# A change to a kernel

A Trainium2 kernel in raw Bass. Each change is traced through the code before it is run; then its result is given, and at the end why.

## The inputs

From the reference program:

~~~python
D_MODEL = 1024
BATCH = 1
SEQ = 256
DEPTH = 2
CHUNK = 64
HG_HEADS = 4
HG_DK = 128
HG_W = HG_HEADS * HG_DK
RET_HEADS = 4
RET_DK = 128
RET_DV = 256
RET_QK = RET_HEADS * RET_DK
RET_V = RET_HEADS * RET_DV
ML_HEADS = 4
ML_DK = 128
ML_DV = 256
ML_QK = ML_HEADS * ML_DK
ML_V = ML_HEADS * ML_DV
CONV_W = 4
D_FF = 4 * D_MODEL
EPS = 1e-6
GATE_CAP = 15.0
ROPE_BASE = 10000.0
N_EVEN = (DEPTH + 1) // 2
N_ODD = DEPTH // 2
EVEN_IN = 4 * HG_W + 2 * RET_QK + 2 * RET_V
EVEN_OUT = HG_W + RET_V
ODD_IN = 2 * ML_QK + 2 * ML_V + 2 * ML_HEADS
DEPTH_2 = 1
DN_HEADS = 4
DN_HEAD_DIM = 128
DN_WIDTH = DN_HEADS * DN_HEAD_DIM
DN_CONV = 4
DN_CHUNK = 64
MB_HEADS = 8
MB_HEAD_DIM = 64
MB_WIDTH = MB_HEADS * MB_HEAD_DIM
MB_BLOCK = 256
MB_TOPK = 3
MB_QCHUNK = 32
N_BRANCH = 2
IN_COLS = 4 * DN_WIDTH + 2 * DN_HEADS + 4 * MB_WIDTH + N_BRANCH * D_MODEL
NORM_EPS = 1e-6
_drawn_inputs = setup_inputs
def setup_inputs(seed=0):
    out = dict(first_inputs(seed))
    for name, value in second_inputs(seed + 1).items():
        if name != "x":
            out[name + "_2"] = value
    return out
def setup_inputs(seed=0):
    import zlib
    import numpy as np
    out = dict(_drawn_inputs(seed))
    spreads = {}
    factors = {'hg_lower_bound': 2.918,
     'od_conv_b': 7.428,
     'g_pre_2': 8.0,
     'g_post_2': 8.0,
     'a_log_2': 5.963,
     'dn_norm_g_2': 8.0}
    for name, (base, spread) in spreads.items():
        noise = np.random.default_rng([zlib.crc32(name.encode()), seed]).standard_normal(out[name].shape)
        drawn = base * np.exp(spread * noise) if base else spread * noise
        out[name] = jnp.asarray(drawn.astype(out[name].dtype))
    for name, factor in factors.items():
        out[name] = (out[name] * factor).astype(out[name].dtype)
    return out
~~~

## The kernel

This version passes the check below. Parts that the changes do not touch are left out, as marked.

~~~python
from contextlib import ExitStack
import numpy as np
import concourse.bass as bass
import concourse.mybir as mybir
from concourse.alu_op_type import AluOpType as ALU
F32 = mybir.dt.float32
F32R = mybir.dt.float32r
BF16 = mybir.dt.bfloat16
ACT = mybir.ActivationFunctionType
AX = mybir.AxisListType.X
P = 128
T = 256
TT = T // P
D = 1024
# ... lines 15 to 23 left out
def plan_tiles():
# ... lines 25 to 57 left out
    feature_major("bk", "w_in", 2056 + 512)
    token_major("bv", "w_in", 2056 + 1024)
    token_major("bz", "w_in", 2056 + 1536)
# ... lines 61 to 88 left out
def plan_lin():
# ... lines 90 to 101 left out
    g += ["n2a0", "n2a1", "dz", "*dk", "dq", "dv", "*drow", "*dbeta", "*dkt", "bq",
          "bk", "*dvt", "bv", "bz", "gd0", "*gate", "gd1", "*dyt", "*bt0", "*bt1", "*bt2",
# ... lines 104 to 107 left out
SPECIAL = {name[1:]: n for n, name in enumerate([g for g in _LIN if g[0] == "*"])}
def level_masks():
    s, t = np.arange(P)[:, None], np.arange(P)[None, :]
    masks = [s == t]
# ... lines 112 to 118 stand in the diff
    ident = np.eye(P, dtype=f)
    ones = np.ones((P, P), f)
    causal = np.concatenate([(s <= t), np.ones((P, P)), (s <= t)], 1).astype(f)
    below = np.where(t <= s, 0.0, NEG)
# ... lines 123 to 128 stand in the diff
    decay = [np.where(w >= 0, np.exp(np.log1p(-2.0 ** (-5 - h)) * np.maximum(w, 0)) * dk ** -0.5, 0.0) for h in range(H)]
    half = dk // 2
    freq = f(10000.0) ** (-np.arange(half, dtype=f) / f(half))
    ang = (np.arange(T, dtype=f)[None, :] * freq[:, None]).astype(f).astype(np.float64)
    cos, sin = np.cos(ang), np.sin(ang)
    even = {"decay": np.concatenate(decay, 1), "cos": np.concatenate([np.tile(cos, (2, 2))], 1),
            "sin": np.concatenate([np.tile(-sin, (1, 2)), np.tile(sin, (1, 2))], 0)}
    return table, {k: v.astype(f) for k, v in even.items()}
def offsets(table):
    at, out = 0, {}
# ... lines 139 to 153 left out
NCOL = _at
ROWS = ["n0post", "n0mpost", "n1post", "n1mpost", "bgate", "gpost"]
O_AT = dict(q=0, k=1024, v=2048, og=4096, w=6144, pt=7680, rows=9216, junk=13568, pre=15616, y=0)
S_AT = dict(k=0, q=1024, v=2048, bq=3072, qg=4096, vb=5120, D=6144, at=7168, X=8192, Y=9216, Pm=10240, am=11264,
# ... lines 158 to 163 stand in the diff
ARENA = 17920
E_AT = dict(qs=0, k=1024, b=2048, D=3072, Z0=4096, Z1=5120, scd=6144, sco=7168, vhg=7680, rq=8704, rk=9728,
            ghg=10752, rv=11776, gret=13824, swap_rq=13824, swap_rk=14848, even=15872, y=0, pt=3072, junk=4608)
LEAD = dict(xs=8192, bias=4096, z=11264, r=17664)
GATE = dict(z=0, src=16, mag=24, e=32, q=40, q2=48, sp=56, sum=64, ealog=72)
# ... lines 169 to 172 left out
def build(nc, weights, cols, rows, const, const_even, masks, x_in, out, stop=None):
    with ExitStack() as ctx:
        def sb(name, shape, dt=F32):
            return ctx.enter_context(nc.sbuf_tensor(name, shape, dt))
        def sem(name):
            return ctx.enter_context(nc.semaphore(name))
        raw_at = -(-nc.sbuf_base // 32) * 32
        raw = sb("raw", [P, RAW, TILE])
        w_lo = nc.alloc_sbuf_tensor_at("w_lo", [P, RAW, TILE], F32R, offset=raw_at)
        w_hi = sb("w_hi", [P, SPLIT, TILE], F32R)
        x = sb("x", [P, TT, D])
        h_both = sb("h_both", [P, 12, 2, T], F32R)
        h_hi, h_lo = h_both[:, :, 0, :], h_both[:, :, 1, :]
        f_hi = sb("f_hi", [P, 2, 4, T], F32R)
        f_lo = sb("f_lo", [P, 2, 4, T], F32R)
        rowbuf = sb("rowbuf", [P, D])
# ... lines 189 to 195 stand in the diff
        arena = sb("arena", [P, ARENA])
        lin = [ctx.enter_context(nc.psum_tensor(f"lin{i}", [P, 1024], F32)) for i in range(2)]
        acc = ctx.enter_context(nc.psum_tensor("acc", [P, 2048], F32))
# ... lines 199 to 202 left out
        def const_of(name, rows_=P):
            return cst[0:rows_, C_AT[name][0]:C_AT[name][1]]
        ident, ones = const_of("ident"), const_of("ones")
        def gate_part(part):
            return part[:, 0, :, :].rearrange("p c t -> p (c t)")
        whole_ones = f_hi[:, 1, 0, 0:P]
        def gate(name, n=8):
# ... lines 210 to 215 stand in the diff
        def low_block(name, i, b, off=0):
            a = S_AT[name] + off + 64 * i
            return arena[64 * b:64 * b + 64, a:a + 64]
        def own_blocks(ap, b, at=None):
            c = 64 * b if at is None else at
            return ap[64 * b:64 * b + 64, :].rearrange("p (n t) -> p n t", n=8)[:, :, c:c + 64]
        def by_tile(ap):
            return ap.rearrange("p (t h) -> p t h", t=TT)
        def ev(name, n=1024, off=0):
            return arena[:, E_AT[name] + off:E_AT[name] + off + n]
# ... lines 226 to 253 left out
        dve_step = sem("dve_step")
# ... lines 255 to 297 left out
        l2_done = sem("l2_done")
        erow_ready = sem("erow_ready")
        kbg_ready = sem("kbg_ready")
# ... lines 301 to 306 stand in the diff
        X_ready = sem("X_ready")
        Y_ready = sem("Y_ready")
        length_ready = sem("length_ready")
# ... lines 310 to 345 left out
            def after(s, n=1):
                seen[s.name] = seen.get(s.name, 0) + n
                eng.wait_ge(s, seen[s.name])
# ... lines 349 to 377 left out
        def _(sp):
# ... lines 379 to 382 left out
            for n in range(1, n_tiles):
# ... lines 384 to 387 left out
                elif n >= RAW:
# ... lines 389 to 399 left out
        def _(pool):
            pool.wait_ge(loaded[1], 16)
            pool.dma_start(msk[:, :], masks).then_inc(s_even, 16)
            pool.dma_start(arena[:, E_AT["even"]:E_AT["even"] + CE_W], const_even).then_inc(s_even, 16)
            for i in range({"even": 1, "mlp0": 2, "odd": 3, "mlp1": 4}.get(stop, 6)):
                if i == 5:
                    for o in range(1, 4):
                        pool.wait_ge(taps_ready, 1 + o)
                        at = S_AT["pre"] + (o - 1) * 1024
                        v, tap = (arena[:, a:a + 1024].rearrange("p (b t) -> p b t", b=4) for a in (S_AT["v"], at))
# ... lines 410 to 426 stand in the diff
                pool.dma_start(rowbuf[:, :], rows[i:i + 1, :].to_broadcast([P, D])).then_inc(s_row, 16)
        @block.tensor
        def _(pe):
# ... lines 430 to 479 left out
            def project_token_major(name, halves=(0, 1), token_tiles=(0, 1), between=None):
                if 0 in halves and 0 in token_tiles:
                    open_pair(name)
                for i in halves:
                    n = FIRST[name] + i
                    hi = high_tile(n)
                    for t in token_tiles:
                        o = pair(name)[:, t * 512:(t + 1) * 512]
                        for k in range(4):
                            w = slice(k * 512, (k + 1) * 512)
                            h = [part[:, t * P:(t + 1) * P] for part in chunk(4 * i + k)]
                            pe.matmul(o, h[0], hi[:, w], start=i == 0 and k == 0, stop=False)
                            pe.matmul(o, h[1], hi[:, w], start=False, stop=False)
                        if between and t == 0:
                            between()
                    lo = low_tile(n)
                    for t in token_tiles:
                        for k in range(4):
                            mm = pe.matmul(pair(name)[:, t * 512:(t + 1) * 512], chunk(4 * i + k)[0][:, t * P:(t + 1) * P],
                                           lo[:, k * 512:(k + 1) * 512], start=False, stop=i == 1 and k == 3)
                    if 1 in token_tiles:
                        mm.then_inc(tile_used, 1)
# ... lines 502 to 538 left out
            def transposes(names, src, first=0, to=None):
                for i, name in enumerate(names):
                    open_pair(name)
                    for c in range(4):
                        for t in range(TT):
                            at = c * T + t * P
                            mm = pe.transpose(pair(name)[:, at:at + P], src(first + 4 * i + c, t), ident)
                    mm.then_inc(lin_special, 1)
                late.extend(((first if to is None else to) + 4 * i, name) for i, name in enumerate(names))
            def turned(t, b, names, done, scaled=False):
# ... lines 549 to 554 left out
                for k in range(4 * b, 4 * b + 4):
                    at = LEAD["xs"] + t * D + k * P
                    src = arena[:, at:at + P] if scaled else x[:, t, k * P:(k + 1) * P]
# ... lines 558 to 721 left out
            def first_projection(name):
# ... lines 723 to 731 left out
                def low(ks):
                    for k in ks:
                        for b in range(2):
                            w = slice(k * 256 + b * P, k * 256 + (b + 1) * P)
                            mm = pe.matmul(pair(name)[:, b * T:(b + 1) * T], w_lo[:, 0, w], h_hi[:, k, :], start=False,
                                           stop=k == DC - 1 and b == 1)
                    return mm
# ... lines 739 to 747 left out
                low(range(4, 8)).then_inc(tile_used, 1)
# ... lines 749 to 857 left out
            def to_columns(which, base, first=0):
                for i, w in enumerate(which):
                    for t in range(TT):
                        at = first + (i * TT + t) * H
                        mm = pe.transpose(acc[:, at:at + H], row(w, base)[:, t * P:(t + 1) * P], ident[0:H, 0:H])
# ... lines 863 to 869 left out
            project_token_major("mv0", (0,), (0,))
            gate_sums()
            project_token_major("mv0", (0,), (1,))
            after(c_gate)
            turned_columns(GATE_ACC["row"], stat[:, 56:64]).then_inc(crow_done, 1)
            project_token_major("mv0", (1,))
            def maximum_columns():
                after(crow_ready)
                for t in range(TT):
                    at = GATE_ACC["m"] + t * H
                    mm = pe.transpose(acc[:, at:at + H], row(8)[:, t * P:(t + 1) * P], ident[0:H, 0:H])
                mm.then_inc(cols_done, 1)
            project_token_major("mv1", (0,), between=maximum_columns)
            after(cols_read)
            columns_as_rows("mrow", [96 + t * H + h for h in range(H) for t in range(TT)])
            project_token_major("mv1", (1,))
# ... lines 886 to 892 left out
            project_token_major("mo0")
# ... lines 894 to 907 left out
            project_token_major("mo1", (0,))
# ... lines 909 to 913 left out
            project_token_major("mo1", (1,), between=first_heads)
# ... lines 915 to 919 left out
            def at(name, n=P, off=0):
                return arena[:, S_AT[name] + off:S_AT[name] + off + n]
            def srow(i):
                return row(i, S_AT["rows"])
            def fill(name, half):
                (project_feature_major if name in ("dk", "dq", "dv", "bq", "bk") else project_token_major)(name, (half,))
            def sum_squares(src):
                after(l2_sq)
                for i in range(8):
                    for b in range(2):
                        mm = pe.matmul(acc[64 * b:64 * b + 64, i:i + 1], at(src, 64, i * P + 64 * b), ones[:, 0:1],
# ... lines 931 to 937 left out
            def head_transposes(name, src):
                open_pair(name)
                for t in range(TT):
                    for h in range(H):
                        i = t * H + h
                        mm = pe.transpose(pair(name)[:, i * P:(i + 1) * P], at(src, P, h * T + t * P), ident)
# ... lines 944 to 953 left out
            fill("dv", 0)
            after(erow_ready)
            to_columns((7, 8, 4, 3), S_AT["rows"], 512)
# ... lines 957 to 973 left out
                k = at("k", P, i * P)
                pe.matmul(acc[:, i * P:(i + 1) * P], k, k, start=True, stop=True)
                mm = pe.matmul(acc[:, 1024 + i * P:1024 + (i + 1) * P], k, at("q", P, i * P), start=True, stop=True)
# ... lines 977 to 1028 stand in the diff
                for part in (f_hi, f_lo):
                    mm = pe.matmul(pair("gate")[:, i * 512:(i + 1) * 512], whole_ones, gate_part(part)[:, i * 512:(i + 1) * 512],
                                   start=part is f_hi, stop=part is f_lo)
            mm.then_inc(lin_special, 1)
            after(Y_ready)
            after(kbg_ready)
            read_out(pe, "dvt")
            for h in range(H):
                pe.matmul(acc[:, h * P:(h + 1) * P], at("Y", P, h * T), at("vb", P, h * P), start=True, stop=True)
                mm = pe.matmul(acc[:, 512 + h * P:512 + (h + 1) * P], at("kbg", P, h * P), at("Y", P, h * T + P), start=True, stop=True)
            mm.then_inc(u_done, 1)
            for h in range(H):
                pe.matmul(acc[:, 1536 + h * P:1536 + (h + 1) * P], at("Y", P, h * T + P), at("vb", P, (H + h) * P),
# ... lines 1042 to 1061 left out
            fill("gd1", 0)
# ... lines 1063 to 1066 left out
            read_out(pe, "bk")
            for g in range(2):
                if g == 1:
                    project_token_major("gd1", (1,), (0,))
                    after(bs_ready)
                for i in range(4):
                    h = 4 * g + i
                    p0 = 64 * (h % 2)
                    q, k = (arena[p0:p0 + 64, S_AT[n] + (h // 2) * T:S_AT[n] + (h // 2 + 1) * T] for n in ("bq", "bk"))
# ... lines 1076 to 1078 left out
            project_token_major("gd1", (1,), (1,))
# ... lines 1080 to 1083 left out
            for g in range(3):
                open_pair(f"bt{g}")
                for i in range(8):
                    mm = pe.transpose(pair(f"bt{g}")[:, i * P:(i + 1) * P], at("s", P, (8 * g + i) * P), ident)
                mm.then_inc(lin_special, 1)
            fill("gm0", 0)
# ... lines 1090 to 1092 left out
            read_out(pe, "bv")
            for h in range(8):
                for t in range(TT):
                    for s in range(t + 1):
                        for b in range(2):
                            o = acc[64 * b:64 * b + 64, t * 512 + h * 64:t * 512 + (h + 1) * 64]
                            mm = pe.matmul(o, at("pt", 64, (3 * h + t + s) * P + 64 * b), at("bv", 64, s * 512 + h * 64),
                                           start=(s == 0), stop=(s == t))
            mm.then_inc(by_done, 1)
            fill("gm0", 1)
            fill("gm1", 0)
# ... lines 1104 to 1106 left out
            fill("gm1", 1)
# ... lines 1108 to 1142 left out
        def _(act):
# ... lines 1144 to 1146 left out
            def link(ins):
                steps[0] += 1
                ins.then_inc(act_step, 1)
                act.wait_ge(act_step, steps[0])
            def split_until(n):
                for j in range(split_next[0], min(n, n_tiles)):
# ... lines 1153 to 1158 left out
                    act.copy(w_hi[:, o % SPLIT, :], raw[:, j % RAW, :]).then_inc(hi_done, 1)
# ... lines 1160 to 1173 left out
            def squares(src, t, c):
                at = 4096 + t * D + c * 512
                act.activation(arena[:, at:at + 512], src, ACT.Square, accum_out=stat[:, 2 * t + c:2 * t + c + 1]).then_inc(ss_ready, 1)
# ... lines 1177 to 1185 left out
            def boundary(name, names, gain, bias=None):
# ... lines 1187 to 1196 left out
                def h_part(t, b):
                    after(xt_done)
                    for k in range(4 * b, 4 * b + 4):
                        src = pair(names[t])[:, k * P:(k + 1) * P]
# ... lines 1201 to 1249 left out
            def gate_rows_out():
                after(gates_done)
                act.copy(arena[0:16, CROSS:CROSS + T], acc[0:16, 1536:1536 + T]).then_inc(gate_rows, 1)
            def all_partitions_out():
                after(rb_done)
                act.copy(arena[:, LEAD["r"]:LEAD["r"] + T], acc[:, 1024:1024 + T]).then_inc(r_ready, 1)
# ... lines 1256 to 1273 left out
            def mlp(l):
# ... lines 1275 to 1278 left out
                for i in range(8):
# ... lines 1280 to 1283 left out
                    if i == 0:
                        after(turned_back)
                        act.copy(r, acc[:, 0:1024]).then_inc(relu_ready, 1)
                    else:
                        for j in range(2):
                            act.wait_ge(tile_used, ORDINAL[FIRST[name] + j] + 1)
                            act.copy(cross(j), part_of_pair(f"{name}.{j}", 1)).then_inc(cross_read, 1)
# ... lines 1291 to 1312 left out
            act.copy(w_hi[:, 0, 1024:2048], raw[:, 0, 1024:2048]).then_inc(hi_done, 1)
# ... lines 1314 to 1322 left out
            def gate_weights(name):
                act.copy(wg_hi, col(name, 0, 64).rearrange("p (k m) -> p k m", k=DC)).then_inc(wg_hi_ready, 1)
# ... lines 1325 to 1338 left out
            def swap_halves(name):
# ... lines 1340 to 1342 left out
                act.copy(to[64:128, :], pair(name)[0:64, :]).then_inc(swap_ready, 1)
# ... lines 1344 to 1406 left out
            def conv_silu(dst, bias=None):
                after(conv_ready)
                silu(dst, bias)
            def silu(dst, bias=None):
                for b in range(4):
                    d = arena[:, dst + b * T:dst + (b + 1) * T]
# ... lines 1413 to 1457 left out
            def at(name, n=1024, off=0):
                return arena[:, S_AT[name] + off:S_AT[name] + off + n]
            def srow(i):
                return row(i, S_AT["rows"])
# ... lines 1462 to 1472 left out
            conv_silu(S_AT["k"])
# ... lines 1474 to 1486 left out
            conv_silu(S_AT["q"])
# ... lines 1488 to 1490 left out
            act.copy(at("qg", 512), acc[:, 512:1024]).then_inc(deg_read, 1)
# ... lines 1492 to 1504 left out
            act.copy(at("beta"), pair("dbeta")[:, :]).then_inc(freed("dbeta"), 1)
# ... lines 1506 to 1510 left out
            taps(3)
            split_until(LAST["dv"] + 4)
            copy_out("bq", at("bq"), splits=False)
# ... lines 1514 to 1523 stand in the diff
            ins.then_inc(freed("dvt"), 1)
            evac = {4: "bv", 6: "bz"}
            for l in range(2, 8):
                if l == 2:
                    split_until(LAST["bq"] + 4)
                    act.wait_ge(qg_ready, 1)
                    copy_out("bk", at("bk"), splits=False)
                else:
# ... lines 1532 to 1540 stand in the diff
                if l == 5:
                    act.copy(whole_ones, ones)
                    act.copy(gate_part(f_hi), ada_acc[:, :, :].rearrange("p i c -> p (i c)")).then_inc(gate_cast, 1)
            copy_out("gd0", at("sig_gd0"), ACT.Sigmoid)
# ... lines 1545 to 1547 left out
            act.copy(at("S", 512), acc[:, 1024:1536]).then_inc(wt_ready, 1)
            load_root()
            after(o_done)
            head_squares(128, S_AT["vb"])
            split_until(LAST["gd0"] + 4)
            to_h(["dyt"], lambda k: col("dnn"), dst=f_hi[:, 1, :, :])
# ... lines 1554 to 1561 left out
            for g in range(3):
                filled(act, f"bt{g}")
                act.copy(at("pt", 1024, g * 1024), pair(f"bt{g}")[:, :]).then_inc(freed(f"bt{g}"), 1)
# ... lines 1565 to 1568 left out
            to_h(["byt"], lambda k: 1.0, dst=f_hi[:, 0, :, :])
# ... lines 1570 to 1578 left out
        def _(dve):
# ... lines 1580 to 1582 left out
            def link(ins):
                steps[0] += 1
                ins.then_inc(dve_step, 1)
                dve.wait_ge(dve_step, steps[0])
            def split_until(n):
                for j in range(split_next[0], min(n, n_tiles)):
                    r = raw[:, j % RAW, :]
                    if is_ada(j):
# ... lines 1591 to 1595 left out
                        for k in range(4):
# ... lines 1597 to 1600 left out
                            elif k < 3:
# ... lines 1602 to 1609 left out
                    dve.tensor_tensor(w_lo[:, j % RAW, :], r, hi.bitcast(F32), ALU.subtract).then_inc(tile_split, 1)
# ... lines 1611 to 1629 left out
            def to_h(names, gain, bias=None, dst=(h_hi, h_lo), first=0):
                for i, name in enumerate(names):
                    for c in range(4):
# ... lines 1633 to 1635 left out
                        src = pair(name)[:, c * T:(c + 1) * T]
                        hi = dst[0][:, k, :].bitcast(F32)
                        lo = dst[1][:, k, :]
                        if bias is None:
                            ins = dve.scalar_tensor_tensor(lo, src, gain(k), hi, ALU.mult, ALU.subtract)
                        else:
                            tmp = arena[:, 4096 + k * T:4096 + (k + 1) * T]
                            link(dve.tensor_scalar(tmp, src, gain(k), bias(k), ALU.mult, ALU.add))
                            ins = dve.tensor_tensor(lo, tmp, hi, ALU.subtract)
# ... lines 1645 to 1661 left out
            def boundary(name, names, gain, bias=None):
# ... lines 1663 to 1675 left out
                def h_part(t, b):
# ... lines 1677 to 1683 left out
                    def src(k):
# ... lines 1685 to 1694 left out
                    dve.tensor_tensor(lo, whole, hi.bitcast(F32), ALU.subtract).then_inc(ht_ready, 1)
# ... lines 1696 to 1770 left out
            def gate_weights(name):
                after(wg_hi_ready)
                w = col(name, 0, 64).rearrange("p (k m) -> p k m", k=DC)
                dve.tensor_tensor(wg_lo, w, wg_hi.bitcast(F32), ALU.subtract).then_inc(wg_ready, 1)
# ... lines 1775 to 1803 left out
            def diffs(l):
                m = (LEVELS + [128])[l - 1]
                if m < 64:
# ... lines 1807 to 1811 left out
                    dve.tensor_tensor(d[:, :, 0, :], edge, b[:, :, 0, :], ALU.subtract).then_inc(diff_ready, 1)
# ... lines 1813 to 1839 left out
            def keep(l):
# ... lines 1841 to 1845 left out
                if l == 7:
# ... lines 1847 to 1849 left out
                    dve.tensor_copy(own_blocks(ev("scd"), 0, 64), upper).then_inc(level_free, 1)
                    return
                src = acc[:, a:a + 512].rearrange("p (n t) -> p n t", n=8)
                msk_l = level_mask(l).rearrange("p (o t) -> p o t", o=1).to_broadcast([P, 8, 64])
                dve.copy_predicated(ev("sco", 512).rearrange("p (n t) -> p n t", n=8), msk_l, src).then_inc(level_free, 1)
# ... lines 1855 to 1861 left out
            def rope(name, dst):
# ... lines 1863 to 1871 left out
                dve.tensor_tensor(ev(dst), ev(dst), swap, ALU.add).then_inc(rope_ready, 1)
# ... lines 1873 to 1897 left out
            def scaled_heads(width, dst, heads, gate=None):
                for t in range(TT):
                    for h in heads:
                        i = t * H + h
                        src = acc[:, i * width:(i + 1) * width]
# ... lines 1903 to 1939 left out
            def mlp(l):
                split_until(past(f"up{l}_0", 2) + 1)
                every = arena[:, LEAD["r"]:LEAD["r"] + T].rearrange("p (o t) -> p o t", o=1).to_broadcast([P, 4, T])
                for i in range(8):
# ... lines 1944 to 1966 left out
                    dve.tensor_tensor(f_lo[:, i % 2, :, :], squares.rearrange("p (c t) -> p c t", c=4), f_hi[:, i % 2, :, :].bitcast(F32),
                                      ALU.subtract).then_inc(f_ready, 1)
# ... lines 1969 to 1974 left out
            def ada_columns(i):
# ... lines 1976 to 1979 left out
                else:
                    j = 4 * (i - 2)
                    dst = ada_col[:, 8 + j:12 + j]
                    dve.tensor_tensor(dst, p, col("bscale", j, 4), ALU.add).then_inc(freed(f"ada{i}"), 1)
# ... lines 1984 to 1992 left out
            def conv(name, pre, dst, weight, chunk, taps=4):
                read_out(dve, name)
                for j in reversed(range(taps)):
                    o = taps - 1 - j
                    for b in range(4):
                        src = arena[:, pre + b * T:pre + (b + 1) * T - o]
# ... lines 1999 to 2018 left out
                link(dve.tensor_scalar(q2, gate("src"), 0.0, None, ALU.max))
                link(dve.scalar_tensor_tensor(sp, sp, 2.0, q2, ALU.mult, ALU.add))
            z_acc = acc[:, GATE_ACC["z"]:GATE_ACC["z"] + 16]
            def magnitude():
                src = gate("src")
                dve.scalar_tensor_tensor(gate("mag"), src, -1.0, src, ALU.mult, ALU.max).then_inc(abs_ready, 1)
# ... lines 2025 to 2033 left out
            link(dve.tensor_scalar(by_tile(gate("src")), th[:, :, 4:8], -15.0, None, ALU.mult))
# ... lines 2035 to 2053 left out
            dve.tensor_tensor(stat[:, 64:72], gate("sum"), acc[:, GATE_ACC["m"]:GATE_ACC["m"] + 8], ALU.subtract).then_inc(cols_read, 1)
# ... lines 2055 to 2058 left out
            for h in range(H):
                src = pair("mrow")[:, h * T:(h + 1) * T]
# ... lines 2061 to 2067 left out
            cm = const_of("causal").rearrange("p (o t) -> p o t", o=1).to_broadcast([P, H, 384])
# ... lines 2069 to 2105 left out
            def at(name, n=1024, off=0):
                return arena[:, S_AT[name] + off:S_AT[name] + off + n]
            def srow(i):
                return row(i, S_AT["rows"])
            split_until(LAST["dz"] + 1)
            conv("dk", S_AT["pre"], S_AT["k"], "convd", 4)
            after(gates_summed)
            z16 = by_tile(gate("z", 16))
            bias = col("dtb", 0, 8).rearrange("p (o h) -> p o h", o=1).to_broadcast([P, TT, 8])
            dve.tensor_tensor(z16, by_tile(z_acc), bias, ALU.add).then_inc(z_gate, 1)
            dve.wait_ge(z_gate, 2)
            link(dve.tensor_copy(by_tile(gate("src")), z16[:, :, 4:8]))
# ... lines 2118 to 2120 left out
            ealog = gate("ealog", 4).rearrange("p (o h) -> p o h", o=1).to_broadcast([P, TT, 4])
            dve.scalar_tensor_tensor(by_tile(gate("sum")), by_tile(gate("sp")), -1.0, ealog, ALU.mult, ALU.mult).then_inc(sp_ready, 1)
            def over_blocks(m):
                return m.rearrange("p (o t) -> p o t", o=1).to_broadcast([P, 8, P])
# ... lines 2125 to 2132 left out
            def normalised(dst, scale):
                after(norm_done)
                dve.scalar_tensor_tensor(at(dst), at(dst), scale, acc[:, 1024:2048], ALU.mult, ALU.mult).then_inc(l2_done, 1)
            def decay_sums():
                after(crow_done)
                link(dve.tensor_tensor_scan(srow(7), const_of("reset", H), acc[0:H, GATE_ACC["row"]:GATE_ACC["row"] + T], 0.0,
                                            ALU.mult, ALU.add))
                g, less, whole, rest = (srow(i).rearrange("p (t a m) -> p t a m", t=TT, a=2) for i in (7, 8, 9, 2))
                def end(a):
                    return g[:, :, a, 63:64].to_broadcast([H, TT, 64])
                dve.tensor_tensor(less[:, :, 0, :], g[:, :, 0, :], end(0), ALU.subtract)
# ... lines 2144 to 2146 left out
                for a in range(2):
                    ins = dve.tensor_tensor(rest[:, :, a, :], end(1), less[:, :, a, :], ALU.subtract)
# ... lines 2149 to 2151 left out
            conv("dq", S_AT["pre"] + 1024, S_AT["q"], "convd", 0)
# ... lines 2153 to 2160 left out
            for h in range(H):
                for t in range(TT):
                    for a in range(2):
                        c = h * T + t * P + a * 64
                        j = 96 + (a * TT + t) * H + h
                        ins = dve.tensor_scalar(at("D", 64, c), pair("drow")[:, c:c + 64], stat[:, j:j + 1], 0.0, ALU.subtract, ALU.min)
# ... lines 2167 to 2180 left out
            d8 = at("D").rearrange("p (n t) -> p n t", n=8)
            link(dve.tensor_tensor(d8, d8, over_blocks(const_of("causal")[:, 0:P]), ALU.mult))
            read_out(dve, "dbeta")
            link(dve.tensor_tensor(at("at"), at("D"), at("beta"), ALU.mult))
# ... lines 2185 to 2196 stand in the diff
            dve.wait_ge(l2_done, 2)
            after(deg_read)
# ... lines 2199 to 2213 stand in the diff
                                      ALU.subtract).then_inc(gate_split, 1)
            after(u_done)
            dve.tensor_copy(at("v0", 512), acc[:, 0:512]).then_inc(v_ready, 1)
            ahead("gd0")
# ... lines 2218 to 2225 left out
            split_until(LAST["gd0"] + 4)
            to_h(["dyt"], lambda k: col("dnn"), dst=(f_hi[:, 1, :, :], f_lo[:, 1, :, :]))
            blk = const_of("block").rearrange("p (o t) -> p o t", o=1).to_broadcast([P, 4, 384])
# ... lines 2229 to 2250 left out
            gated(0, "gd0")
# ... lines 2252 to 2256 left out
            inv = stat[:, 0:16].rearrange("p (n o) -> p n o", o=1).to_broadcast([P, 16, 64])
            dve.tensor_tensor(y16, acc[:, 0:1024].rearrange("p (n d) -> p n d", d=64), inv, ALU.mult).then_inc(by_read, 1)
            after(by_read)
            read_out(dve, "bz")
            dve.tensor_tensor(at("ymb"), at("ymb"), at("bz"), ALU.mult).then_inc(o_used, 1)
            split_until(LAST["gm0"] + 4)
            to_h(["byt"], lambda k: 1.0, dst=(f_hi[:, 0, :, :], f_lo[:, 0, :, :]))
# ... lines 2264 to 2275 left out
def _host_layout(i):
# ... lines 2277 to 2281 left out
    mats = {k: np.asarray(v) for k, v in mats.items()}
    weights = np.empty((len(TILES), P, TILE), np.float32)
    for n, (_, kind, w, a, b) in enumerate(TILES):
# ... lines 2285 to 2287 left out
        elif kind == "B":
# ... lines 2289 to 2292 left out
    def chunks(v):
        return np.asarray(v).reshape(-1, P).T
    g = np.asarray(i["norm_g"])
    cols = np.zeros((P, NCOL), np.float32)
# ... lines 2297 to 2303 left out
    put("hlb", np.concatenate([chunks(r) for r in np.asarray(i["hg_lower_bound"])], 1))
# ... lines 2305 to 2308 left out
    put("convw", np.stack([chunks(r) for r in np.asarray(i["od_conv_w"][0])], 2).reshape(P, -1))
    put("convb", chunks(i["od_conv_b"][0]))
    put("convd", np.stack([chunks(r) for r in np.asarray(i["conv_w_2"][0])], 2).reshape(P, -1))
    b = np.asarray(i["b_ada_2"][0])
# ... lines 2313 to 2317 left out
    put("gateb", np.broadcast_to(np.asarray(i["od_gate_b"][0]).reshape(1, 8), (P, 8)))
    put("alog", np.broadcast_to(np.asarray(i["a_log_2"][0])[None, :], (P, 4)))
    put("dtb", np.broadcast_to(np.concatenate([np.zeros(4, np.float32), np.asarray(i["dt_bias_2"][0])])[None, :], (P, 8)))
    rows = np.stack([g[0, 1], g[0, 3], g[1, 1], g[1, 3], b[2 * D:], np.asarray(i["g_post_2"][0])])
    return {"weights": weights, "cols": cols, "rows": np.ascontiguousarray(rows),
            "const": np.concatenate(list(_C.values()), 1), "const_even": np.concatenate(list(_CE.values()), 1),
            "masks": level_masks(), "x_in": np.asarray(i["x"])}
def kernel(**inputs):
# ... lines 2326 to 2329 left out
    aps = {k: nc.dram_tensor(f"in_{k}", v.shape, mybir.dt.from_np(v.dtype), kind="ExternalInput").ap() for k, v in arrays.items()}
# ... lines 2331 to 2334 left out
~~~

## The check

Each version is built for the chip and then run in the instruction-level simulator with its race detector on. The run must end, and the outputs must be finite and agree with the reference within bounds. A version can fail by a data race, a semaphore race, a deadlock, NaN or inf, wrong values, a read of memory that it has not written, or a refusal by the build. The simulator fills memory that was never written with NaN and refuses most reads of bytes that still belong to an earlier tile.

## Change 1, to the kernel above

~~~diff
--- before.py
+++ after.py
@@ -112,7 +112,8 @@
     for m in LEVELS:
         masks.append((s // (2 * m) == t // (2 * m)) & (s % (2 * m) < m) & (t % (2 * m) >= m))
     out = [masks[1]] + [np.concatenate([m[0:64, 0:64], m[64:P, 64:P]], 0) for m in masks[0:7]]
-    return np.concatenate(out, 1).astype(np.uint16) * np.uint16(0x3F80)
+    small = [np.concatenate([m[r:r + 32, r:r + 32] for r in range(0, P, 32)], 0) for m in masks[0:6]]
+    return np.concatenate(out + small, 1).astype(np.uint16) * np.uint16(0x3F80)
 def constants():
     f = np.float32
     s, t = np.arange(P)[:, None], np.arange(P)[None, :]
@@ -123,6 +124,7 @@
     block = np.concatenate([below, np.zeros((P, P)), below], 1).astype(f)
     reset = np.broadcast_to(np.arange(T) % CHUNK != 0, (P, T)).astype(f)
     table = {"ident": ident, "ones": ones, "causal": causal, "block": block, "reset": reset,
+             "small": np.tile(np.eye(32, dtype=f), (4, 1)),
              "two": np.concatenate([np.tile(np.eye(8, dtype=f), (2, 1)), np.zeros((P - 16, 8), f)], 0)}
     dk = 128
     w = np.arange(T)[None, :] - np.arange(P)[:, None]
@@ -158,6 +160,7 @@
             qk=13312, z=14336, rows=15360,
             pre=10240,
             sqk=9216, sqq=8192, beta=8192,
+            ac=8448, X64=12544, Y32=8704,
             kbg=4608, ke=16640, v0=8192, v1=8704, S=10240, wt=10752,
             bk=1024, bv=2048, bz=0, grow=15360, sig_gd0=7168, sig_gd1=6144,
             ydn=11264, s=8192, pt=11264, ymb=7168, mix=4096, sig_gm0=8192, sig_gm1=9216)
@@ -189,7 +192,7 @@
         ada_acc = sb("ada_acc", [P, 2, 512])
         colbuf = sb("colbuf", [P, NCOL])
         cst = sb("cst", [P, C_W])
-        msk = sb("msk", [P, P + 7 * 64], mybir.dt.uint16)
+        msk = sb("msk", [P, P + 7 * 64 + 6 * 32], mybir.dt.uint16)
         stat = sb("stat", [P, 160])
         ada_col = sb("ada_col", [P, 16])
         gat = sb("gat", [P, 80])
@@ -210,6 +213,13 @@
             return gat[:, GATE[name]:GATE[name] + n]
         def level_mask(l):
             return msk[:, P + 64 * l:P + 64 * (l + 1)]
+        def small_mask(l):
+            at = P + 7 * 64 + 32 * l
+            return msk[:, at:at + 32].rearrange("p (o t) -> p o t", o=1)
+        def small_blocks(ap, r):
+            return ap[32 * r:32 * r + 32, :].rearrange("p (n t) -> p n t", n=8)[:, :, 32 * r:32 * r + 32]
+        def compact(ap, r):
+            return ap[32 * r:32 * r + 32, :].rearrange("p (n t) -> p n t", n=8)
         def low(name, b, off=0):
             a = S_AT[name] + off
             return arena[64 * b:64 * b + 64, a:a + 512]
@@ -301,6 +311,8 @@
         qg_ready = sem("qg_ready")
         at_ready = sem("at_ready")
         am_ready = sem("am_ready")
+        zero_ready = sem("zero_ready")
+        y_near = sem("y_near")
         p_done = sem("p_done")
         p_copied = sem("p_copied")
         lv_done = sem("lv_done")
@@ -410,17 +422,12 @@
                         pool.tensor_tensor(v[:, :, o:T], v[:, :, o:T], tap[:, :, 0:T - o], ALU.add).then_inc(v_conv, 1)
                         pool.wait_ge(v_conv, o)
                     pool.wait_ge(s_even, 32)
-                    for l in range(2, 7):
-                        if l == 2:
-                            pool.wait_ge(at_ready, 1)
-                        if l >= 4:
-                            pool.wait_ge(p_done, l - 2)
-                        for b in range(2):
-                            m = level_mask(l)[64 * b:64 * b + 64, :].bitcast(BF16).rearrange("p (o t) -> p o t", o=1)
-                            ins = pool.tensor_tensor(low("am", b, (l % 2) * 512).rearrange("p (n t) -> p n t", n=8),
-                                                     own_blocks(arena[:, S_AT["at"]:S_AT["at"] + 1024], b),
-                                                     m.to_broadcast([64, 8, 64]), ALU.mult)
-                        ins.then_inc(am_ready, 1)
+                    pool.memset(arena[:, S_AT["Y"]:S_AT["Y"] + 1024], 0.0)
+                    pool.memset(arena[0:64, S_AT["X64"]:S_AT["X64"] + 512], 0.0).then_inc(zero_ready, 1)
+                    pool.wait_ge(at_ready, 1)
+                    for l in range(2, 6):
+                        dst, src = (arena[:, a:a + 256].rearrange("p (n t) -> p n t", n=8) for a in (S_AT["am"] + (l - 2) * 256, S_AT["ac"]))
+                        pool.tensor_tensor(dst, src, small_mask(l).bitcast(BF16).to_broadcast([P, 8, 32]), ALU.mult).then_inc(am_ready, 1)
                     read_out(pool, "gate")
                 elif i > 0:
                     pool.wait_ge(x_done, 2 * TT * i)
@@ -977,52 +984,64 @@
             mm.then_inc(sc_done, 1)
             fill("bq", 0)
             fill("bq", 1)
-            fillers = [(n, i) for n in ("bk", "bv", "bz", "gd0") for i in range(2)]
-            fill(*fillers[0])
+            fill("bk", 0)
             after(silu_ready, 3)
             head_transposes("dvt", "v")
             after(at_ready)
-            after(Y_ready)
-            for i in range(8):
-                mm = pe.transpose(acc[:, i * P:(i + 1) * P], at("Y", P, i * P), ident)
-            mm.then_inc(p_done, 1)
-            fill(*fillers[1])
+            fill("bk", 1)
             def Y_block(i, b):
                 c = S_AT["Y"] + i * P + 64 * b
                 return arena[64 * b:64 * b + 64, c:c + 64]
             def out_block(bank, i, b):
                 c = bank * 512 + 64 * i
                 return acc[64 * b:64 * b + 64, c:c + 64]
-            for l in range(2, 7):
+            def small(name, i, r, off=0):
+                a = S_AT[name] + off + 32 * i
+                return arena[32 * r:32 * r + 32, a:a + 32]
+            def out_small(bank, i, r):
+                c = bank * 512 + 32 * i
+                return acc[32 * r:32 * r + 32, c:c + 32]
+            for l in range(2, 6):
+                name, j = ("bv", "bz")[(l - 2) // 2], l % 2
                 after(am_ready)
                 after(X_ready)
                 for i in range(8):
-                    for b in range(2):
-                        mm = pe.matmul(out_block(0, i, b), low_block("am", i, b, (l % 2) * 512), low_block("X", i, b),
-                                       start=True, stop=True)
+                    for r in range(4):
+                        mm = pe.matmul(out_small(0, i, r), small("am", i, r, (l - 2) * 256), small("X", i, r), start=True, stop=True)
                 mm.then_inc(p_done, 1)
-                fill(*fillers[l])
+                project_token_major(name, (j,), (0,))
                 after(p_copied)
-                if l > 2:
-                    after(Y_ready)
                 for i in range(8):
-                    for b in range(2):
-                        mm = pe.matmul(out_block(1, i, b), Y_block(i, b), low_block("Pm", i, b), start=True, stop=True)
+                    for r in range(4):
+                        mm = pe.matmul(out_small(2, i, r), small("Pm", i, r), small("Y32", i, r), start=True, stop=True)
                 mm.then_inc(lv_done, 1)
-                for i in range(8):
-                    for b in range(2):
-                        mm = pe.matmul(out_block(2, i, b), low_block("Pm", i, b), Y_block(i, b), start=True, stop=True)
-                mm.then_inc(lv_done, 1)
+                project_token_major(name, (j,), (1,))
             after(X_ready)
             for i in range(8):
-                mm = pe.matmul(out_block(0, i, 1), at("at", 64, i * P + 64)[0:64, :], low_block("X", i, 0), start=True, stop=True)
+                for b in range(2):
+                    c = S_AT["at"] + i * P + 64 * b + 32
+                    mm = pe.matmul(out_small(0, i, 2 * b + 1), arena[64 * b:64 * b + 32, c:c + 32], small("X", i, 2 * b), start=True, stop=True)
             mm.then_inc(p_done, 1)
-            fill(*fillers[7])
+            project_token_major("gd0", (0,), (0,))
+            after(p_copied)
+            for i in range(8):
+                for b in range(2):
+                    pe.matmul(out_small(2, i, 2 * b), small("Pm", i, 2 * b + 1), small("Y32", i, 2 * b + 1), start=True, stop=True)
+            for i in range(8):
+                mm = pe.matmul(out_small(1, i, 1), small("Y32", i, 1), small("Pm", i, 1), start=True, stop=True)
+            mm.then_inc(lv_done, 1)
+            project_token_major("gd0", (0,), (1,))
+            after(X_ready)
+            for i in range(8):
+                mm = pe.matmul(out_block(0, i, 1), at("at", 64, i * P + 64)[0:64, :], low_block("X64", i, 0), start=True, stop=True)
+            mm.then_inc(p_done, 1)
+            project_token_major("gd0", (1,), (0,))
             after(p_copied)
             after(Y_ready)
             for i in range(8):
                 mm = pe.matmul(out_block(2, i, 0), low_block("Pm", i, 1), Y_block(i, 1), start=True, stop=True)
             mm.then_inc(lv_done, 1)
+            project_token_major("gd0", (1,), (1,))
             open_pair("gate")
             after(gate_split)
             for i in range(2):
@@ -1514,10 +1533,6 @@
             act.wait_ge(v_conv, 3)
             silu(S_AT["v"])
             split_until(LAST["bq"] + 3)
-            after(p_done)
-            for b in range(2):
-                ins = act.copy(low("X", b).rearrange("p (n t) -> p n t", n=8), own_blocks(acc[:, 0:1024], b))
-            ins.then_inc(X_ready, 1)
             filled(act, "dvt")
             for i in range(8):
                 ins = act.activation(at("vb", P, i * P), pair("dvt")[:, i * P:(i + 1) * P], ACT.Copy, scale=stat[:, 128 + i:129 + i])
@@ -1532,9 +1547,15 @@
                     split_until(LAST["bq"] + 2 + l)
                 after(p_done)
                 if l < 7:
-                    act.copy(at("Pm", 512), acc[:, 0:512]).then_inc(p_copied, 1)
+                    act.copy(at("Pm", 256), acc[:, 0:256]).then_inc(p_copied, 1)
                 else:
                     act.copy(low("Pm", 1), acc[64:P, 0:512]).then_inc(p_copied, 1)
+                if l == 6:
+                    act.wait_ge(X_ready, 5)
+                    act.wait_ge(zero_ready, 1)
+                    for r in range(4):
+                        ins = act.copy(small_blocks(at("Y"), r), compact(at("Y32", 256), r))
+                    ins.then_inc(y_near, 1)
                 split_until(LAST["bq"] + 3 + l)
                 if l in evac:
                     copy_out(evac[l], at(evac[l]), ACT.Silu if l == 6 else ACT.Copy)
@@ -2185,12 +2206,17 @@
             split_until(LAST["dv"] + 2)
             after(sc_done)
             dve.tensor_tensor(at("qk"), at("D"), acc[:, 1024:2048], ALU.mult)
-            dve.tensor_tensor(at("at"), at("at"), acc[:, 0:1024], ALU.mult).then_inc(at_ready, 1)
+            link(dve.tensor_tensor(at("at"), at("at"), acc[:, 0:1024], ALU.mult))
+            for r in range(4):
+                ins = dve.tensor_copy(compact(at("ac", 256), r), small_blocks(at("at"), r))
+            ins.then_inc(at_ready, 1)
+            dve.wait_ge(at_ready, 1)
+            y8, a8 = (at(n, 256).rearrange("p (n t) -> p n t", n=8) for n in ("Y32", "ac"))
+            link(dve.tensor_tensor(y8, a8, small_mask(1).bitcast(BF16).to_broadcast([P, 8, 32]), ALU.mult))
+            eye = const_of("small").rearrange("p (o t) -> p o t", o=1).to_broadcast([P, 8, 32])
+            link(dve.tensor_tensor(y8, eye, y8, ALU.subtract))
+            dve.transpose(at("X", 256), at("Y32", 256)).then_inc(X_ready, 1)
             split_until(LAST["dv"] + 3)
-            dve.wait_ge(at_ready, 1)
-            y8, a8 = (at(n).rearrange("p (n t) -> p n t", n=8) for n in ("Y", "at"))
-            link(dve.tensor_tensor(y8, a8, over_blocks(msk[:, 0:P].bitcast(BF16)), ALU.mult))
-            dve.tensor_tensor(y8, over_blocks(ident), y8, ALU.subtract).then_inc(Y_ready, 1)
             split_until(LAST["bq"] + 3)
             q3 = at("q").rearrange("p (h t) -> p h t", h=H)[:, :, P:T]
             qg = at("qg", 512).rearrange("p (h t) -> p h t", h=H)
@@ -2199,15 +2225,28 @@
             dve.tensor_tensor(qg, q3, qg, ALU.mult).then_inc(qg_ready, 1)
             for l in range(2, 8):
                 split_until(LAST["bq"] + 3 + l)
-                if l < 7:
-                    after(lv_done)
-                    dve.tensor_tensor(at("X", 512), at("X", 512), acc[:, 512:1024], ALU.subtract).then_inc(X_ready, 1)
+                if l == 6:
+                    dve.wait_ge(X_ready, 5)
+                    dve.wait_ge(zero_ready, 1)
+                    x64 = arena[:, S_AT["X64"]:S_AT["X64"] + 512]
+                    for r in range(2):
+                        dst = x64[32 * r:32 * r + 32, :].rearrange("p (n t) -> p n t", n=8)[:, :, 32 * r:32 * r + 32]
+                        dve.tensor_copy(dst, compact(at("X", 256), r))
                 after(lv_done)
-                for b in range(2 if l < 7 else 1):
-                    y = own_blocks(at("Y"), b, None if l < 7 else 64)
-                    p = acc[64 * b:64 * b + 64, 1024:1536].rearrange("p (n t) -> p n t", n=8)
-                    ins = dve.tensor_tensor(y, y, p, ALU.subtract)
-                ins.then_inc(Y_ready, 1)
+                if l < 6:
+                    link(dve.tensor_tensor(at("Y32", 256), at("Y32", 256), acc[:, 1024:1280], ALU.subtract))
+                    dve.transpose(at("X", 256), at("Y32", 256)).then_inc(X_ready, 1)
+                elif l == 6:
+                    dst = x64[32:64, :].rearrange("p (n t) -> p n t", n=8)[:, :, 0:32]
+                    dve.tensor_scalar(dst, compact(acc[:, 512:768], 1), -1.0, None, ALU.mult).then_inc(X_ready, 1)
+                    dve.wait_ge(y_near, 1)
+                    for b in range(2):
+                        dst = at("Y")[64 * b:64 * b + 32, :].rearrange("p (n t) -> p n t", n=8)[:, :, 64 * b + 32:64 * b + 64]
+                        ins = dve.tensor_scalar(dst, compact(acc[:, 1024:1280], 2 * b), -1.0, None, ALU.mult)
+                    ins.then_inc(Y_ready, 1)
+                else:
+                    p = acc[0:64, 1024:1536].rearrange("p (n t) -> p n t", n=8)
+                    dve.tensor_scalar(own_blocks(at("Y"), 0, 64), p, -1.0, None, ALU.mult).then_inc(Y_ready, 1)
                 if l == 5:
                     after(gate_cast)
                     dve.tensor_tensor(gate_part(f_lo), ada_acc[:, :, :].rearrange("p i c -> p (i c)"), gate_part(f_hi).bitcast(F32),
~~~

### Trace

1. Hunks in order.
 - `level_masks` appends six 32-column masks. `msk` grows from 576 to 768 uint16.
 - The constant table gains `small`, 32 columns.
 - `S_AT` gains `ac` 8448..8704, `X64` 12544..13056 and `Y32` 8704..8960.
 - Helpers `small_mask`, `small_blocks` and `compact` appear, with semaphores `zero_ready` and `y_near`.
 - Pool: memsets of `Y` and `X64`, then four `am` products of 256 columns, without `p_done` waits.
 - PE: the first transposes go. Levels 2..5 use 32x32 blocks, level 6 and level 7 are separate, and fillers are split by token half.
 - ACT: the `X` copy goes, `Pm` is 256 wide for l<7, and diagonal blocks of `Y` are copied at l=6.
 - DVE: `ac`, `Y32` and `X` are built in compact form, and `dve.transpose` supplies `X`.

2. Mask shape. 128 + 7*64 + 6*32 = 768, equal to `msk`. `masks[0:6]` holds the identity and, by the old level structure, m=1,2,4,8,16. `small_mask(1)` is m=1, and Pool's l=2..5 are m=2..16, all inside 32-blocks. Growth is 384 + 128 = 512 bytes per partition; the total cannot be formed because `RAW`, `SPLIT` and `NCOL` are left out.

3. Does the compact algebra hold? `ac[32r+s, 32n+t]` is `at[32r+s, 128n+32r+t]`. Start: Y32 = I - A1, X = Y32 transposed. With matmul as lhsT.T @ rhs, P = am^T X, and bank 2 gets Pm^T Y32 = Y am Y. Subtracting gives the level update. The Trainium skill's VectorE page says the VectorE transpose handles 32x32 blocks independently, which is exactly the `[128, 256]` layout needed: block (r, n) stays in place. It does not limit this to 2-byte types. The algebra closes.

4. Level 6. P for b has lhsT rows 64b..64b+31, columns 64b+32 onward, and rhs X block 2b at partition 64b. The result lands in block 2b+1. Bank 2 block 2b gets Pm^T Y32 from partition 64b+32, which is Y0 A Y1. DVE negates it into `Y` rows 64b, columns 64b+32..64b+63. Bank 1 block 1 gets Y32^T Pm, its transpose, for `X64[32:64, 0:32]`. `X64` diagonals come from `compact(at("X", 256), r)`, r=0,1; its upper right is the memset. Correct.

5. Level 7 reads `low_block("X64", i, 0)`, at `[0:64, X64+64i]`, with stride 64 matching the DVE writes. The product goes to partitions 64..127, then to `Pm` upper half, then to bank 2 on 0..63. `Y` there is zero before, so writing `-p` equals the old subtraction. The lower-left of `Y` stays zero from the memset for the later full reads.

6. Semaphore counts.
 - `p_done`: PE 4+1+1 = 6; ACT takes six, l=2..7.
 - `p_copied`: 6 and 6.
 - `lv_done`: PE 4+1+1 = 6; DVE takes one per l, six.
 - `X_ready`: DVE 1 initially, 5 after l=5, 6 at l=6; PE waits 1..4, 5, 6. ACT and DVE wait for 5.
 - `Y_ready`: 1 at l=6, 2 at l=7; PE waits before the level-7 product and before `dvt`. The old count was seven against seven, so the PE list is complete.
 - `am_ready`: 4 and 4.
 `X_ready` formerly had ACT and DVE as writers; now DVE alone. No ambiguous wait appears.

7. Same-engine hazards on DVE. The Trainium skill's VectorE page warns that a following read may be stale without a semaphore. `at` is linked before the `ac` copies; `dve.wait_ge(at_ready, 1)` precedes the mask product; both `y8` writes are linked; each `Y32` subtraction is linked before its transpose. `X` is read at l=6 behind `dve.wait_ge(X_ready, 5)`. All closed.

8. Is the early `Y` memset a race? Range 9216..10240 was `sqk`. Pool passes `taps_ready` 4, and ACT's `taps(3)` follows the `beta` copy, which itself overwrites `sqq` at 8192 and so must follow the PE sums over both squares. That wait is in omitted lines, but the unchanged overlap of `beta` and `sqq` needs it. `X64` lies in tap 3 (12288..13312), read by Pool before `pool.wait_ge(v_conv, 3)`. Silu scratch on ACT is unprinted. The second memset alone increments: each core serves its share in order, and the increment needs all eight cores, so the first is finished too.

9. Compact buffers against `beta` 8192..9216: `at * beta` is linked before `ac`, `Y32` or `X` is written. Later `v0` and `v1` (8192, 8704) come after `u_done`, which is behind Pool's last `am_ready`, PE's reads and ACT's `Y32` read through `Y_ready`. `X64` overlaps `ydn`, written later still.

10. WAR through a middle trip, l=4. PE writes bank 0 after `X_ready` 3, with the previous bank-0 copy behind `p_copied` 2. ACT writes `Pm` after `p_done` 3, behind the previous PE reads since matmuls complete in order. DVE writes `Y32` and `X` after `lv_done` 3. PE's next bank-2 write is behind `p_copied` 4, behind `X_ready` 4, behind the DVE read. All ordered.

11. At l=6 ACT copies `acc[:, 0:256]` including quadrants 0 and 2, not written this time. They hold level 5 results, finite and unused in `Pm`. The last DVE bank reads (1 and 2) precede `Y_ready` 1 before PE rewrites bank 2; bank 0 is rewritten after `X_ready` 6, with ACT's read behind `p_copied` 5.

12. Row tiles in one bank. The skill's PSUM page warns of different row tiles writing the same bank and quadrant. In levels 2..5 row tile r writes quadrant r only. Level 6 maps rows 0,64 to quadrants 1,3 in bank 0, rows 32,96 to 0,2 in bank 2, and row 32 to quadrant 1 in bank 1: distinct within each group, and groups on one bank are separated by waits. Operand starts agree at 0/32/64/96, the legal set.

13. `Y` at l=6 has three writers: Pool, ACT, DVE. ACT waits `zero_ready` 1; DVE waits `y_near` 1 before the cross blocks. ACT's copies need `X_ready` 5, already met when `p_done` 5 arrives. No cycle: PE's level-6 products wait for `X_ready` 5 and `p_copied`, both incremented before ACT's `Y` copies.

14. Can the split fillers deadlock? At trip l PE now raises `tile_used` after `lv` instead of before `p_copied`. After `p_copied`, PE needs neither ACT nor DVE progress on a later tile: the second half reuses a tile already split. A split of the next tile waiting on this `tile_used` is eventually served. `bv` completes at l=3 before the l=4 `copy_out`; `bz` at l=5 before l=6; `gd0` opens after `bv` is freed. Repeated calls with (j,),(0,) then (j,),(1,) match `mv0` and `gd1`; `tile_used` fires once, on `1 in token_tiles`.

15. VectorE inputs: every two-SBUF-input operation starts at partition 0; partial copies have one input. Pool touches no PSUM. The bf16 masks enter ordinary multiplies.

16. Weighing: no fault found. The riskiest access is the early Pool memset of `Y`, with the readers closed by `pool.wait_ge(taps_ready, 1 + o)` and the later writers by `zero_ready` and `y_near`. Residual doubt is unprinted scratch use, SBUF total and fp32 block transpose. The forecast is that the version passes.

Verdict before the run: it passes the check (chance of passing: 84 in 100).

### Result

The version passed the check. It also gave the right result on a Trainium2 chip.

## Why change 1 passed

A near version failed with a data race:

~~~text
RaceCondition: Single-core race (core 0)
WRITE(arena) without proper synchronization with prior op WRITE(arena) which is Activation instruction #447, but this WRITE is only synchronized with Activation instructions through #437.
Prior Instruction I-7019 : ACT Activation out=[dt.float32@arena_set+12288:[[17920, 128], [1, 256]]] in=[dt.float32@arena_set+12288:[[17920, 128], [1, 256]], 0, dt.float32@colbuf_set+130:[[318, 128], [1, 1]], 0] func=ActivationFunctionType.Copy 
Current Instruction I-8523 : DVE TensorCopy wait:S[dve_step]>=158 out=[dt.float32@arena_set+12288:[[17920, 32], [1, 256]]] in=[dt.float32@arena_set+7168:[[17920, 32], [128, 8], [1, 32]]] 
~~~

From that version to this one:

~~~diff
--- before.py
+++ after.py
@@ -161,5 +161,5 @@
             pre=10240,
             sqk=9216, sqq=8192, beta=8192,
-            ac=12288, X64=12544, Y32=8704,
+            ac=8448, X64=12544, Y32=8704,
             kbg=4608, ke=16640, v0=8192, v1=8704, S=10240, wt=10752,
             bk=1024, bv=2048, bz=0, grow=15360, sig_gd0=7168, sig_gd1=6144,
~~~

The weak place is where the new compact buffers sit in `arena`. With `ac=8448`, DVE's first copies fill columns 8448..8704, inside `beta` (8192..9216). ACT's write of `beta` is ahead of DVE's `read_out(dve, "dbeta")`, and DVE's read of it is closed by `link(dve.tensor_tensor(at("at"), at("D"), at("beta"), ALU.mult))`. `X` (8192..8448) and `Y32` (8704..8960) do not meet `ac`.

The near version put `ac` at 12288. Tap 3 starts there too: `S_AT["pre"] + (o - 1) * 1024` gives 12288 for o=3. ACT, after the `beta` copy, issues `taps(3)`. The message names ACT I-7019 writing 12288 with a `colbuf` operand, instruction #447, and DVE I-8523, the `ac` copy from `at` at 7168, ordered only through #437. So DVE's waits covered ACT up to an earlier point and not the tap write. The deciding rule, from the message, is that two engines' writes to the same bytes need a wait chain.

`X64` (12544..13056) still lies in tap 3. Pool clears it after `pool.wait_ge(taps_ready, 1 + o)` and `pool.wait_ge(v_conv, o)`, and DVE writes it after `dve.wait_ge(zero_ready, 1)`.

The trace in hindsight. The forecast was right. Step 9 decided it by tying `ac` to the linked read of `beta`; step 8 identified the tap 3 range and the wait that guards `X64`.

Step 9 is false in "`X64` overlaps `ydn`": with the 1024 columns of `at`'s default, `ydn` is 11264..12288, while `X64` is 12544..13056. The later buffer over `X64` is `pt`, three blocks of 1024 from 11264.

Step 8 rested on left-out waits for `sqk`, and step 14 on left-out pair and split ordering. The pass settles in the simulator the doubts over scratch, space and the fp32 transpose; the chip gave the right result too.

To carry over. When a change places new buffers in a hand-laid arena, list each earlier writer of those columns, prefetches by other engines included, and find the wait that orders it before the new buffer's first write.
